# A change to a kernel

A Trainium2 kernel in Tile. Each change is traced through the code before it is run; then its result is given, and at the end why.

## The inputs

From the reference program:

~~~python
D_MODEL = 2048
BATCH = 1
SEQ = 256
DEPTH = 2
EPS = 1e-5
RWKV_HEAD = 64
RWKV_HEADS = D_MODEL // 2 // RWKV_HEAD
RWKV_DIM = RWKV_HEADS * RWKV_HEAD
DECAY_LORA = 64
ICLR_LORA = 64
GATE_LORA = 128
RWKV_LN_EPS = 64e-5
RWKV_PROJ = 3 * RWKV_DIM + DECAY_LORA + ICLR_LORA + GATE_LORA
RWKV_SPLITS = [RWKV_DIM, 2 * RWKV_DIM, 3 * RWKV_DIM, 3 * RWKV_DIM + DECAY_LORA,
               3 * RWKV_DIM + DECAY_LORA + ICLR_LORA]
GDN_HEAD = 128
GDN_HEADS = D_MODEL // 2 // GDN_HEAD
GDN_DIM = GDN_HEADS * GDN_HEAD
GDN_CONV = 4
GDN_CHUNK = 64
GDN_PROJ = 4 * GDN_DIM + 2 * GDN_HEADS
MIX_DIM = RWKV_DIM + GDN_DIM
PROJ_EVEN = RWKV_PROJ + GDN_PROJ
SSM_DINNER = 2 * D_MODEL
SSM_HEAD = 64
SSM_HEADS = SSM_DINNER // SSM_HEAD
SSM_GROUPS = 8
SSM_STATE = 128
SSM_CONV = 4
SSM_CHUNK = 128
SSM_CONV_DIM = SSM_DINNER + 2 * SSM_GROUPS * SSM_STATE
SSM_PROJ = SSM_DINNER + SSM_CONV_DIM + SSM_HEADS
FFN_HIDDEN = ((8 * D_MODEL + 767) // 768) * 256
~~~

The reference program's inputs, by name, type and shape:

~~~text
x: float32 [1, 256, 2048]
c: float32 [1, 2048]
ada_mix_w: float32 [2, 2048, 6144]
ada_mix_b: float32 [2, 6144]
ada_ffn_w: float32 [2, 2048, 6144]
ada_ffn_b: float32 [2, 6144]
hg_w_in: float32 [1, 2048, 7440]
hg_w_out: float32 [1, 2048, 2048]
rwkv_mu: float32 [1, 3328]
rwkv_w0: float32 [1, 1024]
rwkv_w2: float32 [1, 64, 1024]
rwkv_a0: float32 [1, 1024]
rwkv_a2: float32 [1, 64, 1024]
rwkv_g2: float32 [1, 128, 1024]
rwkv_k_k: float32 [1, 1024]
rwkv_k_a: float32 [1, 1024]
rwkv_r_k: float32 [1, 16, 64]
rwkv_ln_w: float32 [1, 1024]
rwkv_ln_b: float32 [1, 1024]
gdn_conv_w: float32 [1, 4, 3072]
gdn_a_log: float32 [1, 8]
gdn_dt_bias: float32 [1, 8]
gdn_norm_w: float32 [1, 128]
ssm_w_in: float32 [1, 2048, 10304]
ssm_conv_w: float32 [1, 4, 6144]
ssm_conv_b: float32 [1, 6144]
ssm_dt_bias: float32 [1, 64]
ssm_a_log: float32 [1, 64]
ssm_d: float32 [1, 64]
ssm_norm_w: float32 [1, 4096]
ssm_w_out: float32 [1, 4096, 2048]
ffn_w1: float32 [2, 2048, 5632]
ffn_w3: float32 [2, 2048, 5632]
ffn_w2: float32 [2, 5632, 2048]
final_norm_w: float32 [2048]
~~~

## The kernel

This version passes the check below. Parts that the changes do not touch are left out, as marked.

~~~python
import math
from contextlib import ExitStack
import numpy as np
import concourse.bass as bass
import concourse.tile as tile
from concourse import mybir
from concourse._compat import with_exitstack
F32 = mybir.dt.float32
F32R = mybir.dt.float32r
AF = mybir.ActivationFunctionType
ALU = mybir.AluOpType
AX = mybir.AxisListType
PSUM = bass.MemoryType.PSUM
DRAM = bass.MemoryType.DRAM
P = 128
T = 256
KT = 16
NH = 44
NHH = 22
EPS = 1e-5
# ... lines 21 to 38 left out
NROW = _n
_CST = [("ident", 128), ("tri", 128), ("gmask", 256), ("lvl8", 64), ("lvl16", 64), ("blk2", 64), ("ones", 64)]
CST = {}
_n = 0
for _k, _w in _CST:
# ... lines 44 to 60 stand in the diff
PARTS = 3
WORK0 = 6
WORK1 = 10
# ... lines 64 to 68 left out
QUEUE = 0.0
# ... lines 70 to 77 left out
def _constants():
# ... lines 79 to 85 left out
    for b in (8, 16):
        for q, j in enumerate(j for j in range(P) if j // b % 2 == 0):
# ... lines 88 to 95 left out
def halves(n):
    return [n] if n <= 8 else [(n + 1) // 2, n // 2]
def spans(n, m):
# ... lines 99 to 105 stand in the diff
                + spans(KT - c, KE) + spans(KT, 16 - KE))
    if phase == "in1":
        return [SLAB1] * KT + halves(KT) * (81 - SLAB1)
    if phase == "out1":
        return halves(KT) * 32
    return [SLABF] * KT + halves(KT) * (2 * NHH - SLABF) + halves(11) * 32 + halves(KT) * 2 * NHH + halves(11) * 32
def _slab(w, n):
    t = _tiles(w)
    return [t[:n, :, k].transpose(1, 0, 2) for k in range(KT)] + list(t[n:])
# ... lines 115 to 126 left out
def prepare(i):
# ... lines 128 to 142 left out
    d["rows"] = np.concatenate([
        i["gdn_a_log"][0], i["gdn_dt_bias"][0], i["ssm_a_log"][0], i["ssm_dt_bias"][0]])[None, :]
    d["cst"] = _constants()
    z = np.zeros((64, 1024), np.float32)
    lora = np.stack([
        np.concatenate([i["rwkv_w2"][0], z], 0),
        np.concatenate([z, i["rwkv_a2"][0]], 0), i["rwkv_g2"][0]], 1)
    d["lora"] = np.ascontiguousarray(lora.reshape(P, 3, 8, P).transpose(2, 0, 1, 3))
    d["crow"] = i["c"]
# ... lines 152 to 166 stand in the diff
                           if b - a <= 4 else [wo[q, :, a:b] for q in m])
    c = CUTS[-2]
    d["out0"] = _stream(sum((cut(range(KM), a, b) for a, b in zip(CUTS, CUTS[1:-1])), [])
                        + cut(range(KM, KE), 0, c) + cut(range(KE), c, KT) + cut(range(KE, 16), 0, KT), "out0")
# ... lines 171 to 175 left out
    order = [w[:, 10240:], np.zeros((2048, 64), np.float32)]
# ... lines 177 to 193 left out
class Clock:
# ... lines 195 to 203 left out
        self.free, self.wr, self.rd, self.alias, self.mark, self.dma = {}, {}, {}, {}, 0.0, 0.0
        self.last = {}
    def at(self, eng):
        return self.free.get(eng, 0.0)
    def since(self, name):
        return max(d.get(name, (0.0,))[0] for d in (self.wr, self.rd))
# ... lines 210 to 212 left out
        for _, k in list(x.ap)[1:]:
# ... lines 214 to 246 left out
                     and x.bass_ap.tensor.name.startswith("bank") for x in list(i.outs) + list(i.ins))
# ... lines 248 to 308 left out
        self.gen, self.after = gen, after
        self.ready, self.done, self.wait, self.running = 0.0, False, None, False
@with_exitstack
def trunk(ctx: ExitStack, tc: tile.TileContext, I, out):
    nc = tc.nc
    clock = Clock()
    V, S, G, PE, SP = (Ordered(tc, e, clock) for e in (nc.vector, nc.scalar, nc.gpsimd, nc.tensor, nc.sync))
    pool = lambda name, bufs=1, **k: ctx.enter_context(tc.tile_pool(name=name, bufs=bufs, **k))
    cp = pool("cp")
    wp = pool("wp")
    mp = pool("mp")
# ... lines 320 to 323 left out
    ET = mybir.EngineType
    def nm(s):
        uid[0] += 1
        return f"{s}_{uid[0]}"
    def mm(out_, lhsT, rhs, start, stop):
        PE.matmul(out_, lhsT, rhs, start=start, stop=stop)
# ... lines 330 to 335 left out
    banks = [pp_.tile([P, 512], F32, name=f"bank{q}") for q in range(8)]
    name_of = lambda t: t.name if hasattr(t, "name") else t.tensor.name
    bname = [name_of(b) for b in banks]
    busy = set()
    mine = [[]]
    def bank(keep=False, spare=SPARE):
        if keep and len(mine) == 1:
            force(lambda: len(busy) < 8 - spare)
        q = min((q for q in range(8) if q not in busy),
                key=lambda q: clock.since(bname[q]))
        busy.add(q)
# ... lines 347 to 354 stand in the diff
        c.running = True
        try:
            c.wait = next(c.gen)
        except StopIteration:
            c.done = True
            chains.remove(c)
        c.running = False
        c.ready = max(clock.mark, c.ready)
        clock.mark = m
        busy.difference_update(mine.pop())
    def blocked(c):
        return c.running or any(not a.done for a in c.after) or (c.wait is not None and not c.wait())
# ... lines 367 to 379 left out
    def spawn(gen, after=()):
        c = Chain(gen, list(after))
        c.ready = clock.at(ET.PE)
        chains.append(c)
        return c
# ... lines 385 to 391 left out
    x_in = tc.tile_pool(name="xin", bufs=1, side="right", reuse_waits="tile")
    x0 = x_in.__enter__().tile([P, KT, T], F32, name="xin")
    cst = cp.tile([P, NCST], F32, name="cst")
    prm = cp.tile([P, NPRM], F32, name="prm")
    rows = cp.tile([P, NROW], F32, name="rows")
    silc = cp.tile([P, 2048], F32, name="silc")
    SP.dma_start(silc, I["crow"].to_broadcast([P, 2048]))
# ... lines 399 to 405 stand in the diff
    h2 = (hhi, hlo)
    def K(name, n=None):
        w = dict(_CST)[name] if n is None else n
        return cst[:, CST[name]:CST[name] + w]
    zeros = cp.tile([P, 1], F32R, name="zeros")
    S.activation(zeros, cst[:, CST["blk2"] + 2:CST["blk2"] + 3], AF.Copy)
    ident, tri = K("ident"), K("tri")
    ones1 = K("ones", 64)
    gmask = cst[:, CST["tri"]:CST["tri"] + 384]
    def prc(name, j=0, n=1):
        return prm[:, COL[name] + j:COL[name] + j + n]
# ... lines 417 to 423 left out
    mod = cp.tile([P, 4, 48], F32, name="mod")
    seq, adaq = [], []
    def pieces(phase):
        r, o = [], 0
        for n in sizes(phase):
            r.append(("w", I[phase][o:o + n * P * P].rearrange("(p f) -> p f", p=P), n))
            o += n * P * P
        return r
    def plan(w, adas):
        a = [r + (e,) for r in adas for e in range(2)]
        adaq.extend(r + (len(seq) + int(DUE * i * len(w) / len(a)),) for i, r in enumerate(a))
        seq.extend(w)
    ada_of = lambda l, qs: [(l, q, n) for q in qs for n in range(16)]
# ... lines 437 to 445 stand in the diff
    plan(wf1[:88], ada_of(3, (2,)))
    plan(wf1[88:], [])
# ... lines 448 to 453 stand in the diff
    after_ada = {}
    adat = [wp.tile([P, 1024], F32, name=f"adat{q}") for q in range(ADAS)]
    aname = [name_of(t) for t in adat]
    adas = []
# ... lines 458 to 473 stand in the diff
        rfree.append(q)
        issue_raw()
    def issue_ada():
        while adaq and len(adas) < ADAS and adaq[0][4] <= st["item"] + EARLY:
            q = next(q for q in range(ADAS) if q not in [a[0] for a in adas])
            if adas and clock.since(aname[q]) > clock.at(ET.PE) + QUEUE:
                return
            adas.append((q,) + adaq.pop(0))
            load_ada(adat[q], *adas[-1][1:5])
    def ada_half(t, l, r, n, e):
        if e == 0:
            sums[l, r, n] = cp.tile([P, 1], F32, tag="adap", name=nm("adap"), bufs=6)
        pt = sums[l, r, n]
        o = mod[:, l, 16 * r + n:16 * r + n + 1] if e else pt
        V.tensor_tensor_reduce(t, t, silc[:, 1024 * e:1024 * (e + 1)], 1.0,
                               pt if e else prc("adab", 48 * l + 16 * r + n), ALU.mult, ALU.add, o)
        if e:
            if r == 1:
                V.tensor_scalar(o, o, 1.0, None, ALU.add)
            known.add((l, r, n))
# ... lines 494 to 507 left out
    def modc(l, r, n):
        while (l, r, n) not in known:
            if not adas:
                q = adaq[0][:4] + (0,)
                adaq[0] = q
                issue_ada()
            take_ada()
        return mod[:, l, 16 * r + n:16 * r + n + 1]
    def split_next():
        while st["item"] < len(seq):
            i = st["item"]
            issue_raw(i)
            force(lambda: st["raw"] > i)
            it, q = seq[i], raws[i]
# ... lines 522 to 533 stand in the diff
                n = (it[2] - st["off"] + 1) // 2
            a, b = st["off"] * P, (st["off"] + n) * P
            hi = wp.tile([P, PIECE * P], F32R, tag="whi", name=nm("whi"), bufs=PARTS)
            lo = wp.tile([P, PIECE * P], F32R, tag="wlo", name=nm("wlo"), bufs=PARTS)
            S.activation(hi[:, :b - a], rawt[q][:, a:b], AF.Copy)
            parts.append((hi, lo, n))
            st["off"] += n
            end = st["off"] == it[2]
            if end:
                st["off"] = 0
                st["item"] += 1
                raws.pop(i)
            lows.append((hi, lo, a, b, q, end))
            return
    def low_parts():
        while lows:
            hi, lo, a, b, q, end = lows.pop(0)
            V.tensor_tensor(lo[:, :b - a], rawt[q][:, a:b], hi[:, :b - a].bitcast(F32), ALU.subtract)
            if end:
# ... lines 553 to 559 stand in the diff
    def prefetch():
        while len(parts) < PARTS - 1 and st["item"] < len(seq):
            split_next()
    def lin_tile(ps, act, kts, first=True, last=True):
        lin_tiles([ps], act, kts, [first], [last])
    def lin_tiles(pss, act, kts, first, last):
        kts = list(kts)
        units = [(ps, kt, f and kt == kts[0], z and kt == kts[-1])
                 for ps, f, z in zip(pss, first, last) for kt in kts]
        while units:
            hi, lo, n = next_piece()
# ... lines 571 to 574 left out
    def next_piece():
        if not parts:
            split_next()
        low_parts()
        piece = parts.pop(0)
        while len(parts) < PARTS - 2 and st["item"] < len(seq):
            split_next()
        return piece
    def products(units, hi, lo, o, act):
        ahi, alo = act
        n = len(units)
        lag = min(LAG, n)
        w = lambda t, i: t[:, (o + i) * P:(o + i + 1) * P]
        for i in range(n + lag):
            if i < n:
                ps, kt, a, z = units[i]
                PE.matmul(ps, w(hi, i), ahi[:, kt, :], start=a, stop=False)
                PE.matmul(ps, w(hi, i), alo[:, kt, :], start=False, stop=False)
            if i >= lag:
                ps, kt, a, z = units[i - lag]
                PE.matmul(ps, w(lo, i - lag), ahi[:, kt, :], start=False, stop=z)
            if i % STEP == STEP - 1 or i == n + lag - 1:
                low_parts()
                issue_raw()
                run()
                if max(clock.at(ET.DVE), clock.at(ET.Activation)) < clock.at(ET.PE) + SOON:
                    prefetch()
                fill_ada()
    def clear(b):
        PE.matmul(b, zeros.to_broadcast([P, P]), zeros.to_broadcast([P, 512]), start=True, stop=False)
    def lin_slab(ps, act, ahead):
# ... lines 606 to 619 stand in the diff
    def rpow(o, ps, n, scale, eps, expo=half_neg):
        t = mp.tile([P, 4], F32, tag="rpow", name=nm("rpow"), bufs=4)
        V.tensor_scalar(t[:, :n], ps, scale, eps, ALU.mult, ALU.add)
        G.tensor_tensor(o, t[:, :n], expo[:, :n], ALU.pow)
    def bcast_tok(rb, rst):
        for n in range(2):
            mm(rb[:, n * P:(n + 1) * P], rst[:, n:n + 1].to_broadcast([P, P]), ident, True, True)
    sqa, todo = {}, {}
    def sum_sq(sq):
        if "a" not in sqa:
            sqa["a"] = cp.tile([P, T], F32, tag="sqacc", name=nm("sqacc"), bufs=1)
            V.tensor_copy(sqa["a"], sq)
        else:
            V.tensor_tensor(sqa["a"], sqa["a"], sq, ALU.add)
    def rstd_x():
        ps = bank(True)
        for n in range(2):
            mm(ps[:, 64 * n:64 * n + 64], sqa["a"][:, n * P:(n + 1) * P], ones1, True, True)
        sqa.pop("a")
        r = cp.tile([P, 2], F32, tag="rstd", name=nm("rstd"), bufs=2)
        rpow(r, ps[:, 0:128:64], 2, 1.0 / 2048, EPS)
        release(ps)
        rb = bank(True)
        bcast_tok(rb, r)
# ... lines 644 to 662 stand in the diff
        ms = range(m, m + len(ps))
        for o, m in zip(ps, ms):
            V.scalar_tensor_tensor(x[:, m, :], o, modc(l, 2, m), x[:, m, :], ALU.mult, ALU.add)
        if nxt is None:
            return
        last = nxt[0] == 4
        for k in sorted(todo):
            if (nxt[0], 1, k) in known:
                todo.pop(k)()
        sq = [mp.tile([P, T], F32, tag="sq", name=nm("sq"), bufs=1) if last else nxt[1][:, m, :] for m in ms]
        for q, m in zip(sq, ms):
# ... lines 674 to 680 left out
    def ffn(l, x, told, tnew):
        pss = [bank(True, 2) for q in range(SLABF // 2)]
# ... lines 683 to 685 left out
        with tc.tile_pool(name=f"ffn{l}", bufs=1, reuse_waits="tile") as fp:
# ... lines 687 to 730 left out
    def fill(pool, mx, name, shape, n, zero=None):
        pool.clear()
        for q in range(n):
            pool.append(mx.tile(shape, F32, name=f"{name}{q}"))
# ... lines 735 to 759 left out
    def tri_inverse(zt, sl):
# ... lines 761 to 770 left out
        for s_ in range(7):
            sh = [64, s_ + 1, 7 - s_]
# ... lines 773 to 832 left out
    def softplus(o, v, n, w):
        a, e, s, q, p = (w.get(n) for _ in range(5))
        V.scalar_tensor_tensor(a, v, -1.0, v, ALU.mult, ALU.max)
        S.activation(e, a, AF.Exp, scale=-1.0)
# ... lines 837 to 842 left out
        for c in (13, 11, 9, 7, 5, 3):
            V.scalar_tensor_tensor(p, p, 1.0 / c, q, ALU.add, ALU.mult)
        V.scalar_tensor_tensor(p, p, 1.0, s, ALU.add, ALU.mult)
# ... lines 846 to 852 stand in the diff
        for (o, src, w, bias), c in zip(items, pads):
            y = ws.get()
            S.activation(c[:, 3:], src, AF.Copy)
            if bias is None:
                S.activation(y, src, AF.Copy, scale=w[3])
# ... lines 858 to 864 stand in the diff
                V.scalar_tensor_tensor(y, c[:, q:q + T], w[q], y, ALU.mult, ALU.add)
            yield
        for o, w, c, y in tl:
            S.activation(c[:, 3:], y, AF.Tanh, scale=0.5)
        yield
        for o, w, c, y in tl:
            V.scalar_tensor_tensor(o, c[:, 3:], 1.0, y, ALU.add, ALU.mult)
        pfree.extend(pads)
# ... lines 873 to 882 stand in the diff
            tp(o[:, c * n:(c + 1) * n], f[0:n, c * P:(c + 1) * P])
        w.put(f)
        return o
    n2 = lambda q: q.rearrange("p (n t) -> p n t", n=2)
    xg, xt = {}, {}
    def open_x(name):
        xg[name] = tc.tile_pool(name=name, bufs=1, side="right", reuse_waits="tile")
        x = xg[name].__enter__().tile([P, KT, T], F32, name=name)
        xt[name] = x
        return x
    def close_x(name):
        xg[name].__exit__(None, None, None)
    def layer0(pss):
        with tc.tile_pool(name="y0", bufs=1, reuse_waits="tile") as yp:
            ymix = yp.tile([P, KT, T], F32, name="ymix0")
            part = yp.tile([P, KE - KM, T], F32, name="part0")
            c = CUTS[-2]
            with tc.tile_pool(name="mi0", bufs=1, reuse_waits="tile") as ip, \
                    tc.tile_pool(name="mx0", bufs=1, reuse_waits="tile") as mx:
                chain_of = mixer0(ymix, mx, ip, pss)
                pss = []
                for a, b in zip(CUTS, CUTS[1:-1]):
                    partial(a, b, ymix, chain_of, pss)
                for m in range(KM, KE, 2):
                    ps = bank(True)
                    both(ps, range(c), True, [True, True])
                    S.activation(part[:, m - KM:m - KM + 2, :], n2(ps), AF.Copy)
                    release(ps)
                drain()
            x = open_x("x0")
            load_x = lambda m: SP.dma_start(x[:, m:m + 4, :], I["xT"][:, m:m + 4, :])
            for m in (0, KM):
                load_x(m)
            t = open_x("t0")
            partial(c, KT, ymix, chain_of, pss)
            for m in (4, KM + 4):
                load_x(m)
            for m in range(KM, 16, 2):
                ps = bank(True)
                both(ps, range(c if m < KE else 0, KT), True, [True, True])
                for b, q in ((pss.pop(0), m - KM), (ps, m)):
                    o = [half(b, i) for i in range(2)]
                    if KM <= q < KE:
                        z = part[:, q - KM:q - KM + 2, :]
                        V.tensor_tensor(z, z, n2(b), ALU.add)
                        o = [z[:, i, :] for i in range(2)]
                    out_tiles(0, q, o, x, (1, t))
                    release(b)
        return x
    def half(b, i):
        return b[:, i * T:(i + 1) * T]
# ... lines 934 to 941 left out
        for kt in range(a, b):
# ... lines 943 to 948 left out
    def mixer0(ymix, mx, ip, pss):
        zt = {b: ip.tile([P, 512], F32, name=f"z{b}") for b in (8, 16)}
# ... lines 951 to 965 left out
        fill(pfree, mx, "pad", [P, T + 3], PADS, lambda q: q[:, 0:3])
        fill(lfree, mx, "lora", [P, 2, P], 2)
        fill(tfree, mx, "thw", [P, 258], 1, lambda q: n2(q)[:, :, 0:1])
        pre = mx.tile([P, 26 + 16 + 8], F32, name="pre0")
        omu, hw0, ha0, hka = pre[:, :26], pre[:, 26:34], pre[:, 34:42], pre[:, 42:50]
        V.tensor_scalar(omu, prc("mu", 0, 26), -1.0, 1.0, ALU.mult, ALU.add)
        V.tensor_scalar(hw0, prc("w0", 0, 8), 0.5, None, ALU.mult)
        V.tensor_scalar(ha0, prc("a0", 0, 8), 0.5, None, ALU.mult)
        V.tensor_scalar(hka, prc("ka", 0, 8), 0.5, None, ALU.mult)
        oka = mx.tile([P, 8], F32, name="oka")
        V.tensor_scalar(oka, prc("ka", 0, 8), -0.5, 1.0, ALU.mult, ALU.add)
# ... lines 977 to 1027 stand in the diff
        return chain_of
    def shift(items):
        pads = yield from take(pfree, len(items))
        for (o, ps, muc, omu), c in zip(items, pads):
            S.activation(c[:, 3:], ps, AF.Copy, scale=prc("mu", muc))
        yield
# ... lines 1034 to 1073 stand in the diff
        mm(pa[:, 0:T], lora[:, 0, :], la, True, True)
        mm(pa[:, T:2 * T], lora[:, 1, :], la, True, True)
        th3 = n2(thw)
        S.activation(th3[:, :, 1:], n2(pa[:, 0:T]), AF.Tanh, scale=0.5, bias=hw0[:, jc])
        S.activation(ta, pa[:, T:2 * T], AF.Tanh, scale=0.5, bias=ha0[:, jc])
        V.tensor_scalar(th3[:, :, 1:], th3[:, :, 1:], 1.0, None, ALU.add)
        for n in range(2):
            V.tensor_tensor_scan(c[:, 129 * n:129 * n + 129], ones1[:, 0:1].to_broadcast([P, 129]),
                                 thw[:, 129 * n:129 * n + 129], 0.0, ALU.mult, ALU.add)
        tfree.append(thw)
        lfree.append(lora)
# ... lines 1085 to 1093 left out
        S.activation(E, cc, AF.Exp, scale=KAPPA)
# ... lines 1095 to 1106 left out
        S.activation(ta, ta, AF.Identity, scale=hka[:, jc], bias=oka[:, jc])
# ... lines 1108 to 1111 left out
        sq = k
        S.activation(sq, k, AF.Square, scale=prc("kk", j))
# ... lines 1114 to 1125 left out
        for n, src in enumerate((v[:, 0:P], v[:, P:T], B[:, 0:P], Kt[:, 0:P])):
# ... lines 1127 to 1146 left out
        U = iv.U
        RS, y = nAT[:, 0:T], nAT[:, T:2 * T]
        bv, g2, S0 = iv.Tm[:, 0:T], iv.Tm[:, T:T + P], iv.Tm[:, T + P:2 * T]
# ... lines 1150 to 1155 left out
        for n in range(2):
            ns = slice(n * P, (n + 1) * P)
            pr = bank()[:, 0:P]
# ... lines 1159 to 1170 left out
            for h in range(2):
                m = 2 * n + h
                S.activation(SA[:, 64 * h:64 * h + 64], pu[:, 64 * h:64 * h + 64], AF.Copy,
                             scale=nrn[:, m:m + 1])
# ... lines 1175 to 1185 left out
            for h in range(2):
                m = 2 * n + h
                o = lambda c: py[c, 64 * h:64 * h + 64]
                ts = slice(n * P + 64 * h, n * P + 64 * h + 64)
# ... lines 1190 to 1207 left out
        V.tensor_tensor(h4(yc), h4(yc), st_[:, 8:12].unsqueeze(2).to_broadcast([P, 4, 64]), ALU.mult)
# ... lines 1209 to 1214 left out
        S.activation(yf, ps_o[:, 0:T], AF.Identity, scale=prc("lnw", j), bias=prc("lnb", j))
        V.tensor_tensor(yf, yf, ps_o[:, T:2 * T], ALU.add)
        pg = bank()
        mm(pg[:, 0:T], g2, lg, True, True)
# ... lines 1219 to 1230 stand in the diff
        V.tensor_tensor(n2(u), p3[:, :, 8:16], rowc("gdt").unsqueeze(1).to_broadcast([P, 2, 8]), ALU.add)
        softplus(sp, u, 16, w)
        S.activation(ea, rowc("gal"), AF.Exp)
        V.scalar_tensor_tensor(n2(gg), n2(sp), -1.0, ea.unsqueeze(1).to_broadcast([P, 2, 8]),
                               ALU.mult, ALU.mult)
        yield
        ps2 = bank()
        mm(ps2[:, 0:16], tri, gg, True, True)
        V.tensor_copy(gcc, ps2[:, 0:16])
        S.activation(egc, gcc, AF.Exp)
        V.tensor_scalar(negc, egc, -1.0, None, ALU.mult)
        yield
        ps3 = bank()
        tp(ps3[0:16, 0:P], gcc)
        row = w.get(P)
        V.tensor_copy(row[0:16, :], ps3[0:16, 0:P])
        scr = dr.tile([16, P], F32, name="gscr")
        yield
        SP.dma_start(scr, row[0:16, :])
        w.end()
        lastr = t("lastr", 8)
        yield
        SP.dma_start(lastr, scr[0:8, P - 1:P].rearrange("h o -> o h").to_broadcast([P, 8]),
                     allow_slow_non_contiguous=True)
        yield
        wse = t("wse", 8)
        V.tensor_tensor(wse, lastr, gcc[:, 0:8], ALU.subtract)
        S.activation(wse, wse, AF.Exp)
# ... lines 1259 to 1268 stand in the diff
        big = sl.big[:, 0:1536].rearrange("p (i q t) -> p i q t", i=2, q=3)
        iv, = yield from take(inverses, 1)
        nAT, R, QK = iv.nAT, sl.a, sl.b
        half = lambda q, i: q[:, i * T:(i + 1) * T]
        st_ = []
        for i in range(2):
# ... lines 1275 to 1277 left out
            E = half(iv.Tm, i)
# ... lines 1279 to 1281 left out
            sq = [half(iv.U, a) for a in range(2)]
# ... lines 1283 to 1285 left out
            for n in range(2):
                S.activation(E[:, n * P:(n + 1) * P], E[:, n * P:(n + 1) * P], AF.Relu, scale=-1.0,
                             bias=gcc[:, 8 * n + h:8 * n + h + 1])
# ... lines 1289 to 1321 left out
            for n in range(2):
                S.activation(R[:, i * T + n * P:i * T + (n + 1) * P], ps_t[:, n * P:(n + 1) * P], AF.Copy,
                             scale=ivk[:, n:n + 1])
# ... lines 1325 to 1329 left out
        U = iv.U
# ... lines 1331 to 1408 left out
    def layer1(x, told):
        pss = [bank(True, 2) for q in range(4)]
# ... lines 1411 to 1413 left out
        with tc.tile_pool(name="y1", bufs=1, reuse_waits="tile") as yp:
            ymix = yp.tile([P, 32, T], F32, name="ymix1")
            with tc.tile_pool(name="mx1", bufs=1, reuse_waits="tile") as mx:
# ... lines 1417 to 1426 left out
            with tc.tile_pool(name="yo1", bufs=1, reuse_waits="tile") as fp:
# ... lines 1428 to 1436 left out
    def mixer1(ymix, mx, pss):
# ... lines 1438 to 1461 left out
        def gate_end(g):
# ... lines 1463 to 1482 left out
            rb = bank()
# ... lines 1484 to 1488 left out
        for g in range(8):
            if g >= 2:
                force(lambda: ssd[g - 2].done)
            cv = [ssd[g - 1] if g else prev]
            bc, xs = t("bc", 512, 2), t("xs", 1024, 2)
            for i2 in range(3):
                if pss:
                    ps = pss.pop(0)
                else:
                    ps = bank(True)
                    for i in range(2):
                        lin_tile(ps[:, i * T:(i + 1) * T], h2, range(KT))
                dst = xs[:, (i2 - 1) * 512:i2 * 512] if i2 else bc
                its = []
                for i in range(2):
# ... lines 1504 to 1510 stand in the diff
        force(lambda: all(c.done for c in ends[:4]))
# ... lines 1512 to 1518 stand in the diff
        V.tensor_tensor(n2(u), n2(ps[:, 0:128]), rowc("sdt").unsqueeze(1).to_broadcast([P, 2, 64]), ALU.add)
        softplus(dt, u, 128, w)
        S.activation(ea, rowc("sal"), AF.Exp)
        V.scalar_tensor_tensor(n2(a), n2(dt), -1.0, ea.unsqueeze(1).to_broadcast([P, 2, 64]),
# ... lines 1523 to 1525 left out
        ps2 = bank()
        mm(ps2[:, 0:128], tri, a, True, True)
        mm(ps2[:, 128:192], K("ones", 1).to_broadcast([P, P]), a[:, 0:64], True, True)
        V.tensor_copy(ac, ps2[:, 0:128])
# ... lines 1530 to 1538 left out
    def ssd_group(g, bT, cT, xs, pre, t, ymix, zs):
# ... lines 1540 to 1563 left out
        ps = bank()
# ... lines 1565 to 1573 left out
        for n in range(2):
            for h in range(8):
                q = n * 8 + h
                S.activation(M[:, q * P:(q + 1) * P], M[:, q * P:(q + 1) * P], AF.Relu, scale=-1.0,
                             bias=ac[:, 64 * n + 8 * g + h:64 * n + 8 * g + h + 1])
# ... lines 1579 to 1584 left out
        S.activation(state, pst, AF.Copy, scale=0.5)
# ... lines 1586 to 1596 left out
        for i2 in range(2):
            psy = bank(True)
            for i in range(2):
                for n in range(2):
# ... lines 1601 to 1606 left out
                    if n == 1:
                        for e in range(2):
                            h = 4 * i2 + 2 * i + e
                            o = psy[64 * e:64 * e + 64, i * T + P:i * T + 2 * P]
                            mm(o, state[:, h * 64:(h + 1) * 64], ce[:, h * P:(h + 1) * P], False, True)
                if i == 0:
                    yield
            for i in range(2):
                q = 2 * i2 + i
                o, y = xs[:, q * T:(q + 1) * T], ymix[:, 4 * g + q, :]
                V.scalar_tensor_tensor(o, o, sd2[:, q:q + 1], psy[:, i * T:(i + 1) * T], ALU.mult, ALU.add)
# ... lines 1618 to 1645 stand in the diff
    rb = rstd_x()
    for q in range(4):
        o = x[:, 4 * q:4 * q + 4, :]
        V.tensor_tensor(o, o, rb[:, 0:T].unsqueeze(1).to_broadcast([P, 4, T]), ALU.mult)
        SP.dma_start(out[:, 4 * q:4 * q + 4, :], o)
    close_x("x0")
def kernel(**inputs):
    import concourse.bacc as bacc
    from concourse.bass_utils import run_bass_kernel_spmd
# ... lines 1655 to 1663 left out
~~~

## The check

Each version is built for the chip and then run in the instruction-level simulator with its race detector on. The run must end, and the outputs must be finite and agree with the reference within bounds. A version can fail by a data race, a semaphore race, a deadlock, NaN or inf, wrong values, a read of memory that it has not written, or a refusal by the build. The simulator fills memory that was never written with NaN and refuses most reads of bytes that still belong to an earlier tile. Tile gives a tile its slot at its first write; tiles of one tag take their slots in the order in which the code first writes them, while other ready work may be reordered; a deadlock over slots is found when the kernel is built.

## Change 1, to the kernel above

~~~diff
--- before.py
+++ after.py
@@ -44,17 +44,31 @@
     CST[_k] = _n
     _n += _w
 NCST = _n
-ORDER0 = [(q[0], int(q[1:])) for q in "r0 r1 g0 r2 z0 r3 g1 r4 z1 r5 g2 r6 r7 g3 z2 z3".split()]
+ORDER0 = [(q[0], int(q[1:])) for q in "r0 r1 z0 g0 r2 r3 g1 r4 z1 r5 g2 r6 r7 g3 z2 z3".split()]
 LATENCY = 4.0
 _AT = {q: i + (0.5 if q[0] == "z" else LATENCY) for i, q in enumerate(k + str(j) for k, j in ORDER0)}
 YORDER0 = sorted(range(KT), key=lambda q: _AT[f"r{q}"] if q < 8 else max(_AT[f"g{q // 2 - 4}"], _AT[f"z{q // 2 - 4}"]))
 CUTS = [0, 9, 12, 16]
+FIRST0 = "gates v0 la lg r0 k0 r1 k1 v1 V0 Q0 K0 z0 z1".split()
+def _names0():
+    out = list(FIRST0)
+    for k, j in ORDER0:
+        if k == "r":
+            q = [f"{z}{j}" for z in "rkv"]
+        elif k == "g":
+            q = [f"{z}{h}" for h in (2 * j, 2 * j + 1) for z in "QKV"]
+        else:
+            q = [f"z{2 * j}", f"z{2 * j + 1}"]
+        out += [z for z in q if z not in out]
+    return out
+NAMES0 = _names0()
 KE = 14
 KM = 8
-SLAB0, SLAB1, SLABF = 8, 7, 8
+SLAB0, SLAB1, SLABF = len(FIRST0), 7, 8
 STEP = 1
 LAG = 4
 SOON = 1000.0
+INI = 6
 RAW = 5
 PIECE = 8
 LEAD = 2
@@ -99,7 +113,7 @@
     return [2 * n] * (m // 2) if n <= 4 else halves(n) * m
 def sizes(phase):
     if phase == "in0":
-        return [SLAB0] * KT + halves(KT) * (59 - SLAB0)
+        return halves(SLAB0) * KT + halves(KT) * (59 - SLAB0)
     if phase == "out0":
         c = CUTS[-2]
         return (sum((spans(b - a, KM) for a, b in zip(CUTS, CUTS[1:-1])), []) + spans(c, KE - KM)
@@ -152,15 +166,17 @@
     ada = np.stack([i[n][l].T for l in range(2) for n in ("ada_mix_w", "ada_ffn_w")])
     d["ada"] = np.ascontiguousarray(ada.reshape(4, 48, P, 2, 1024).transpose(0, 1, 3, 2, 4))
     w = i["hg_w_in"][0]
-    order = [w[:, 7424:7440], np.zeros((2048, P - 16), np.float32), w[:, 3072:3328]]
-    for k, j in ORDER0:
-        if k == "r":
-            order += [w[:, 1024 * q + P * j:1024 * q + P * (j + 1)] for q in range(3)]
-        elif k == "g":
-            order += [w[:, 3328 + 1024 * q + P * h:3328 + 1024 * q + P * (h + 1)]
-                      for h in (2 * j, 2 * j + 1) for q in range(3)]
+    at = {"r": 0, "k": 1024, "v": 2048, "Q": 3328, "K": 3328 + 1024, "V": 3328 + 2048, "z": 3328 + 3072}
+    order = []
+    for q in NAMES0:
+        if q == "gates":
+            order += [w[:, 7424:7440], np.zeros((2048, P - 16), np.float32)]
+        elif q in ("la", "lg"):
+            o = 3072 + P * (q == "lg")
+            order.append(w[:, o:o + P])
         else:
-            order.append(w[:, 3328 + 3072 + 256 * j:3328 + 3072 + 256 * (j + 1)])
+            o = at[q[0]] + P * int(q[1:])
+            order.append(w[:, o:o + P])
     d["in0"] = _stream(_slab(np.concatenate(order, 1), SLAB0), "in0")
     wo = _tiles(i["hg_w_out"][0])[:, :, YORDER0]
     cut = lambda m, a, b: ([np.concatenate([wo[q, :, a:b], wo[q + 1, :, a:b]], 1) for q in m[::2]]
@@ -347,8 +363,14 @@
         if not keep:
             mine[-1].append(q)
         return banks[q]
-    def release(t):
-        busy.discard(next(q for q in range(8) if banks[q] is t))
+    def release(*ts):
+        for t in ts:
+            if isinstance(t, list):
+                t[1] -= 1
+                if t[1]:
+                    continue
+                t = t[0]
+            busy.discard(next(q for q in range(8) if banks[q] is t))
     def step(c):
         mine.append([])
         m, clock.mark = clock.mark, 0.0
@@ -399,7 +421,6 @@
     S.dma_start(x0, I["xT"])
     S.dma_start(cst, I["cst"])
     S.dma_start(prm, I["prm"])
-    S.dma_start(rows, I["rows"].to_broadcast([P, NROW]))
     S.activation(silc, silc, AF.Silu)
     hhi = cp.tile([P, KT, T], F32R, name="hhi")
     hlo = cp.tile([P, KT, T], F32R, name="hlo")
@@ -437,9 +458,9 @@
     w0, wf1 = pieces("in0"), pieces("ffn1")
     for n in range(KT + 1):
         if n < KT:
-            seq.extend(("a", 0, r, n, e) for r in (1, 0) for e in range(2))
+            seq.extend(("a", 0, r, n) for r in (1, 0))
         if n > 0:
-            seq.append(w0.pop(0))
+            seq.extend(w0.pop(0) for _ in halves(SLAB0))
     plan(w0 + pieces("out0"), ada_of(0, (2,)) + ada_of(1, (1, 0)))
     plan(pieces("ffn0"), ada_of(1, (2,)) + ada_of(2, (1, 0, 2)))
     plan(pieces("in1") + pieces("out1"), ada_of(3, (1, 0)))
@@ -448,6 +469,11 @@
     rawt = [wp.tile([P, 1024], F32, name=f"raw{q}") for q in range(RAW)]
     rname = [name_of(t) for t in rawt]
     rfree = list(range(RAW))
+    ini = ExitStack()
+    inip = ini.enter_context(tc.tile_pool(name="ini", bufs=1, reuse_waits="tile"))
+    init = [inip.tile([P, 2, 1024], F32, name=f"ini{q}") for q in range(INI)]
+    iname = [name_of(t) for t in init]
+    ifree = list(range(INI))
     st = {"raw": 0, "item": 0, "off": 0}
     lows = []
     raws, parts, known, sums = {}, [], set(), {}
@@ -458,16 +484,20 @@
     def load_ada(t, l, r, n, e):
         SP.dma_start(t, I["ada"][l, 16 * r + n, e])
     def issue_raw(upto=-1):
-        while st["raw"] < len(seq) and rfree:
-            q = min(rfree, key=lambda q: clock.since(rname[q]))
-            if st["raw"] > upto and clock.since(rname[q]) > clock.at(ET.PE) + QUEUE:
+        while st["raw"] < len(seq):
+            it = seq[st["raw"]]
+            free, names = (rfree, rname) if it[0] == "w" else (ifree, iname)
+            if not free:
                 return
-            rfree.remove(q)
-            it = seq[st["raw"]]
+            q = min(free, key=lambda q: clock.since(names[q]))
+            if st["raw"] > upto and clock.since(names[q]) > clock.at(ET.PE) + QUEUE:
+                return
+            free.remove(q)
             if it[0] == "w":
                 SP.dma_start(rawt[q][:, :it[2] * P], it[1])
             else:
-                load_ada(rawt[q], *it[1:])
+                l, r, n = it[1:]
+                SP.dma_start(init[q], I["ada"][l, 16 * r + n].rearrange("e p f -> p e f"))
             raws[st["raw"]] = q
             st["raw"] += 1
     def free_raw(q):
@@ -522,12 +552,18 @@
             if it[0] == "a":
                 raws.pop(i)
                 st["item"] += 1
-                ada_half(rawt[q], *it[1:])
-                free_raw(q)
-                if it[4]:
-                    hook(it[1:4])
-                    if not after_ada:
-                        hook()
+                l, r, n = it[1:]
+                t = init[q].rearrange("p e f -> p (e f)")
+                o = mod[:, l, 16 * r + n:16 * r + n + 1]
+                V.tensor_tensor_reduce(t, t, silc, 1.0, prc("adab", 48 * l + 16 * r + n), ALU.mult, ALU.add, o)
+                if r == 1:
+                    V.tensor_scalar(o, o, 1.0, None, ALU.add)
+                known.add((l, r, n))
+                ifree.append(q)
+                issue_raw()
+                hook(it[1:4])
+                if not after_ada:
+                    hook()
                 continue
             n = min(PIECE, it[2] - st["off"])
             if 0 < it[2] - st["off"] - n < PIECE // 2:
@@ -553,7 +589,7 @@
                 free_raw(q)
     hooks = []
     def hook(row=None):
-        while len(hooks) > (row is not None):
+        while hooks:
             hooks.pop(0)()
         if row in after_ada:
             hooks.append(after_ada.pop(row))
@@ -606,14 +642,17 @@
         last = {name_of(p): i for i, p in enumerate(ps)}
         for q in last:
             clear(banks[bname.index(q)])
+        n = LEAD + 1
         for kt in range(KT):
-            for k in range(LEAD + 1 if kt == 0 else 1):
-                k = kt + LEAD if kt else k
-                if k < KT:
-                    ahead(k)
-            hi, lo, n = next_piece()
-            products([(p, kt, False, kt == KT - 1 and last[name_of(p)] == i) for i, p in enumerate(ps)],
-                     hi, lo, 0, act)
+            for k in range(n + 1) if kt == 0 else (kt + n,):
+                for i, q in enumerate((k, k - 1)):
+                    if 0 <= q < KT:
+                        ahead(q, i)
+            units = [(p, kt, False, kt == KT - 1 and last[name_of(p)] == i) for i, p in enumerate(ps)]
+            while units:
+                hi, lo, w = next_piece()
+                products(units[:w], hi, lo, 0, act)
+                del units[:w]
     def split(hi, lo, src):
         S.activation(hi, src, AF.Copy)
         V.tensor_tensor(lo, src, hi.bitcast(F32), ALU.subtract)
@@ -644,19 +683,22 @@
         return rb
     def scaled(l, t, x, kt):
         S.activation(t[:, kt, :], x[:, kt, :], AF.Copy, scale=modc(l, 1, kt))
-    def shifted(l, u, kt):
+    def shifted(l, u, kt, stage):
         sh = modc(l, 0, kt)
-        S.activation(hhi[:, kt, :], u, AF.Identity, bias=sh)
-        V.scalar_tensor_tensor(hlo[:, kt, :], u, sh, hhi[:, kt, :].bitcast(F32), ALU.add, ALU.subtract)
+        if stage == 0:
+            S.activation(hhi[:, kt, :], u, AF.Identity, bias=sh)
+        else:
+            V.scalar_tensor_tensor(hlo[:, kt, :], u, sh, hhi[:, kt, :].bitcast(F32), ALU.add, ALU.subtract)
     def norm_mod(l, t):
         rb = rstd_x()
         t = xt[t]
-        def ahead(kt):
-            if kt in todo:
-                todo.pop(kt)()
-            V.tensor_tensor(t[:, kt, :], t[:, kt, :], rb[:, :T], ALU.mult)
-            shifted(l, t[:, kt, :], kt)
-            if kt == KT - 1:
+        def ahead(kt, stage):
+            if stage == 0:
+                if kt in todo:
+                    todo.pop(kt)()
+                V.tensor_tensor(t[:, kt, :], t[:, kt, :], rb[:, :T], ALU.mult)
+            shifted(l, t[:, kt, :], kt, stage)
+            if stage and kt == KT - 1:
                 release(rb)
         return ahead
     def out_tiles(l, m, ps, x, nxt=None):
@@ -846,7 +888,7 @@
         V.tensor_scalar(p, p, 2.0, None, ALU.mult)
         V.scalar_tensor_tensor(o, v, 0.0, p, ALU.max, ALU.add)
         w.put(a, e, s, q, p)
-    def conv_silu(ps, items):
+    def conv_silu(rel, items):
         pads = yield from take(pfree, len(items))
         ws = yield from claim(len(items))
         tl = []
@@ -858,7 +900,7 @@
             else:
                 S.activation(y, src, AF.Identity, scale=w[3], bias=bias)
             tl.append((o, w, c, y))
-        release(ps)
+        release(*rel)
         yield
         for o, w, c, y in tl:
             for q in range(3):
@@ -873,10 +915,10 @@
         ws.end()
     def taps(wname, i, n):
         return [prc(wname, q * n + i) for q in range(4)]
-    def tok_major(ps, n, w):
+    def tok_major(ps, n, w, rel):
         f = w.get()
         S.activation(f[0:n, :], ps[0:n, 0:T], AF.Copy)
-        release(ps)
+        release(*rel)
         yield
         o = bank()
         for c in range(2):
@@ -977,51 +1019,49 @@
         def lin(ps):
             lin_tile(ps, h2, range(KT))
         g0 = {"done": set(), "gate": set()}
-        gates = spawn(gdn_gates(mx, pss.pop(0), g0))
-        ps = pss.pop(0)
+        def sums(*names):
+            got, rel, b, n = [], [], None, 0
+            for q in names:
+                if q in pre_:
+                    ap, share = pre_.pop(q)
+                    got.append(ap)
+                    rel.append(share)
+                    continue
+                if n % 2 == 0:
+                    b = bank(True)
+                    rel.append(b)
+                o = half(b, n % 2)
+                lin(o)
+                got.append(o)
+                n += 1
+            return got, rel
+        pre_ = pss
+        gates = spawn(gdn_gates(mx, *sums("gates"), g0))
         la = mx.tile([P, T], F32, name="la")
         lg = mx.tile([P, T], F32, name="lg")
-        low = spawn(low_rank(ps, omu, la, lg))
+        low = spawn(low_rank(*sums("la", "lg"), omu, la, lg))
         chain_of = {q: [] for q in range(KT)}
         for kind, j in ORDER0:
             if kind == "r":
                 force(lambda: lfree)
                 lora = lfree.pop(0)
                 SP.dma_start(lora, I["lora"][j, :, 0:2])
-                if pss:
-                    ps = pss.pop(0)
-                else:
-                    ps = bank(True)
-                    lin(ps[:, 0:T])
-                    lin(ps[:, T:2 * T])
-                if pss:
-                    ps2 = pss.pop(0)
-                else:
-                    ps2 = bank(True)
-                    lin(ps2[:, 0:T])
-                c = spawn(rwkv_pair(j, ps, ps2, la, lg, lora, (omu, hw0, ha0, hka, oka), mx, ip, zt,
-                                    ymix), after=[low])
+                c = spawn(rwkv_pair(j, *sums(f"r{j}", f"k{j}", f"v{j}"), la, lg, lora, (omu, hw0, ha0, hka, oka),
+                                    mx, ip, zt, ymix), after=[low])
                 ys = [j]
             elif kind == "g":
                 own = []
                 got = spawn(gdn_slot(own))
                 cv = [gates, got]
-                for i in range(2):
-                    h = 2 * j + i
-                    ps = bank(True)
-                    lin(ps[:, 0:T])
-                    lin(ps[:, T:2 * T])
-                    cv.append(spawn(gdn_conv(ps, own, i, [(0, T, 8 + h), (1, 0, h)]), after=[got]))
-                    ps2 = bank(True)
-                    lin(ps2[:, 0:T])
-                    cv.append(spawn(gdn_conv(ps2, own, i, [(2, 0, 16 + h)]), after=[got]))
+                for h in (2 * j, 2 * j + 1):
+                    (q, k), rel = sums(f"Q{h}", f"K{h}")
+                    cv.append(spawn(gdn_conv(own, h % 2, [(0, k, 8 + h), (1, q, h)], rel), after=[got]))
+                    (v,), rel = sums(f"V{h}")
+                    cv.append(spawn(gdn_conv(own, h % 2, [(2, v, 16 + h)], rel), after=[got]))
                 c = spawn(gdn_pair(j, own, g0, mx, ip, zt, ymix), after=cv)
                 ys = [8 + 2 * j, 9 + 2 * j]
             else:
-                ps = bank(True)
-                for i in range(2):
-                    lin(ps[:, i * T:(i + 1) * T])
-                c = spawn(z_gate(j, ps, g0, ymix))
+                c = spawn(z_gate(j, *sums(f"z{2 * j}", f"z{2 * j + 1}"), g0, ymix))
                 ys = [8 + 2 * j, 9 + 2 * j]
             for q in ys:
                 chain_of[q].append(c)
@@ -1034,40 +1074,38 @@
         for (o, ps, muc, omu), c in zip(items, pads):
             V.scalar_tensor_tensor(o, ps, omu[:, muc:muc + 1], c[:, 2:2 + T], ALU.mult, ALU.add)
         pfree.extend(pads)
-    def low_rank(ps, omu, la, lg):
-        yield from shift([(la, ps[:, 0:T], 24, omu), (lg, ps[:, T:2 * T], 25, omu)])
-        release(ps)
+    def low_rank(src, rel, omu, la, lg):
+        yield from shift([(la, src[0], 24, omu), (lg, src[1], 25, omu)])
+        release(*rel)
         yield
         S.activation(la[0:64, :], la[0:64, :], AF.Tanh)
         S.activation(lg, lg, AF.Tanh, scale=0.5)
         V.tensor_scalar(lg, lg, 0.5, 0.5, ALU.mult, ALU.add)
-    def z_gate(j, ps, g0, ymix):
+    def z_gate(j, src, rel, g0, ymix):
         ws = yield from claim(2)
         th = [ws.get() for _ in range(2)]
         for i in range(2):
-            S.activation(th[i], ps[:, i * T:(i + 1) * T], AF.Tanh, scale=0.5)
+            S.activation(th[i], src[i], AF.Tanh, scale=0.5)
         yield
         for i in range(2):
             h = 2 * j + i
             y = ymix[:, 8 + h, :]
             z = th[i] if h in g0["done"] else y
-            V.scalar_tensor_tensor(z, th[i], 1.0, ps[:, i * T:(i + 1) * T], ALU.add, ALU.mult)
+            V.scalar_tensor_tensor(z, th[i], 1.0, src[i], ALU.add, ALU.mult)
             if h in g0["done"]:
                 V.tensor_tensor(y, y, z, ALU.mult)
             else:
                 g0["gate"].add(h)
-        release(ps)
+        release(*rel)
         ws.end()
-    def rwkv_pair(j, ps, ps2, la, lg, lora, hp, mx, ip, zt, ymix):
+    def rwkv_pair(j, src, rel, la, lg, lora, hp, mx, ip, zt, ymix):
         omu, hw0, ha0, hka, oka = hp
         jc = slice(j, j + 1)
         sl, = yield from take(slots, 1)
         r, k, v, ta = (sl.big[:, q * T:(q + 1) * T] for q in range(4))
         cc, c = (sl.big[:, 4 * T + 258 * q:4 * T + 258 * (q + 1)] for q in range(2))
-        yield from shift([(r, ps[:, 0:T], j, omu), (k, ps[:, T:2 * T], 8 + j, omu),
-                          (v, ps2[:, 0:T], 16 + j, omu)])
-        release(ps)
-        release(ps2)
+        yield from shift([(r, src[0], j, omu), (k, src[1], 8 + j, omu), (v, src[2], 16 + j, omu)])
+        release(*rel)
         yield
         thw, = yield from take(tfree, 1)
         pa = bank()
@@ -1219,12 +1257,12 @@
         V.tensor_tensor(ymix[:, j, :], yf, pg[:, 0:T], ALU.mult)
         slots.append(sl)
         inverses.append(iv)
-    def gdn_gates(mx, pr, g0):
+    def gdn_gates(mx, src, rel, g0):
         t = lambda s, n=16: mx.tile([P, n], F32, name="gg" + s)
         beta, gg, gcc, egc, negc = t("be"), t("g"), t("gcc"), t("egc"), t("negc")
         u, sp, ea = t("u"), t("sp"), t("ea", 8)
         w = yield from claim(6)
-        ps = yield from tok_major(pr, 16, w)
+        ps = yield from tok_major(src[0], 16, w, rel)
         p3 = n2(ps[:, 0:32])
         S.activation(n2(beta), p3[:, :, 0:8], AF.Tanh, scale=0.5)
         V.tensor_scalar(beta, beta, 0.5, 0.5, ALU.mult, ALU.add)
@@ -1259,10 +1297,9 @@
         g0["g"] = beta, gcc, egc, negc, wse, scr
     def gdn_slot(own):
         own += yield from take(slots, 1)
-    def gdn_conv(ps, own, i, parts):
+    def gdn_conv(own, i, parts, rel):
         q = own[0].big[:, 0:1536].rearrange("p (i q t) -> p i q t", i=2, q=3)[:, i]
-        yield from conv_silu(ps, [(q[:, a, :], ps[:, o:o + T], taps("gcw", c, 24), None)
-                                  for a, o, c in parts])
+        yield from conv_silu(rel, [(q[:, a, :], src, taps("gcw", c, 24), None) for a, src, c in parts])
     def gdn_pair(j, own, g0, mx, ip, zt, ymix):
         beta, gcc, egc, negc, wse, scr = g0["g"]
         sl = own[0]
@@ -1504,7 +1541,7 @@
                     c = 4 * g + 2 * i2 - 2 + i if i2 else 32 + 8 * i + g
                     its.append((dst[:, i * T:(i + 1) * T], ps[:, i * T:(i + 1) * T],
                                 taps("scw", c, 48), prc("scb", c)))
-                cv.append(spawn(conv_silu(ps, its)))
+                cv.append(spawn(conv_silu([ps], its)))
             ssd.append(spawn(ssd_group(g, bc[:, 0:T], bc[:, T:2 * T], xs, pre + [scr], t, ymix, zs), after=cv))
             ends.append(spawn(gate_end(g), after=ends[g - 2:g - 1] + [ssd[g]]))
             gate(g)
@@ -1512,7 +1549,7 @@
     def ssd_steps(pr, pre, scr):
         hdt, ac, wsd = pre
         w = yield from claim(9)
-        ps = yield from tok_major(pr, 64, w)
+        ps = yield from tok_major(pr, 64, w, [pr])
         u, dt, a, b = (w.get() for _ in range(4))
         row = b[:, P:T]
         ea, u, dt, a = u[:, P:P + 64], u[:, 0:P], dt[:, 0:P], a[:, 0:P]
@@ -1618,28 +1655,43 @@
                 V.tensor_tensor(y, y, o, ALU.mult)
             release(psy)
             yield
+    t0 = open_x("tin")
+    pq = bank(True)
     for kt in range(KT):
-        sq = mp.tile([P, T], F32, tag="sq", name=nm("sq"), bufs=1)
-        S.activation(sq, x0[:, kt, :], AF.Square)
-        sum_sq(sq)
-    rb0 = rstd_x()
-    t0 = open_x("tin")
+        S.activation(t0[:, kt, :], x0[:, kt, :], AF.Square)
+    for n in range(2):
+        for kt in range(KT):
+            mm(pq[:, 64 * n:64 * n + 64], t0[:, kt, n * P:(n + 1) * P], ones1, kt == 0, kt == KT - 1)
+    r0 = cp.tile([P, 2], F32, tag="rstd", name=nm("rstd"), bufs=2)
+    rpow(r0, pq[:, 0:128:64], 2, 1.0 / 2048, EPS)
+    release(pq)
+    pq = bank(True)
+    bcast_tok(pq, r0)
+    rb0 = inip.tile([P, T], F32, name="rb0")
+    S.activation(rb0, pq[:, 0:T], AF.Copy)
+    release(pq)
+    S.dma_start(rows, I["rows"].to_broadcast([P, NROW]))
+    for kt in range(KT):
+        G.tensor_tensor(x0[:, kt, :], x0[:, kt, :], rb0, ALU.mult)
     def first(kt):
         def f():
-            scaled(0, t0, x0, kt)
-            V.tensor_tensor(t0[:, kt, :], t0[:, kt, :], rb0[:, :T], ALU.mult)
+            u = t0[:, kt, :]
+            S.activation(u, x0[:, kt, :], AF.Identity, scale=modc(0, 1, kt), bias=modc(0, 0, kt))
+            S.activation(hhi[:, kt, :], u, AF.Copy)
+            G.tensor_tensor(hlo[:, kt, :], u, hhi[:, kt, :].bitcast(F32), ALU.subtract)
         return f
     for kt in range(KT):
-        after_ada[(0, 1, kt)] = first(kt)
-        after_ada[(0, 0, kt)] = (lambda kt: lambda: shifted(0, t0[:, kt, :], kt))(kt)
-    pss = [bank(True, 2) for q in range(5)]
-    lin_slab([pss[0][:, 0:T], pss[1][:, 0:T], pss[1][:, T:2 * T], pss[2][:, 0:T], pss[2][:, T:2 * T],
-              pss[3][:, 0:T], pss[4][:, 0:T], pss[4][:, T:2 * T]], h2,
-             lambda kt: None)
-    release(rb0)
+        after_ada[(0, 0, kt)] = first(kt)
+    pss, pre_ = [bank(True, 1) for q in range(SLAB0 // 2)], {}
+    for i, q in enumerate(FIRST0):
+        if i % 2 == 0:
+            share = [pss[i // 2], 2]
+        pre_[q] = (pss[i // 2][:, i % 2 * T:(i % 2 + 1) * T], share)
+    lin_slab([pre_[q][0] for q in FIRST0], h2, lambda kt, stage: None)
+    ini.close()
     close_x("tin")
     x_in.__exit__(None, None, None)
-    x = layer0(pss)
+    x = layer0(pre_)
     ffn(1, x, "t0", "t0b")
     layer1(x, "t0b")
     ffn(3, x, "t1", None)
~~~

### Trace

**Step 1. The hunks in order.**
- ORDER0 moves z0 ahead of g0. FIRST0 and NAMES0 are new; SLAB0 goes 8 → 14; INI = 6.
- `sizes("in0")` gives `halves(14) * KT`; the host order of `w` follows NAMES0.
- `release` takes several banks, or lists `[bank, count]`.
- The `rows` DMA moves later.
- `seq` holds whole ada rows and two weight pieces per kt. A pool `ini` has six [P,2,1024] tiles; `issue_raw` and `split_next` serve them.
- `hook` drains fully. `lin_slab` loops over pieces and calls `ahead(k, stage)`.
- `conv_silu`, `tok_major`, `low_rank`, `z_gate`, `rwkv_pair`, `gdn_gates` and `gdn_conv` take `src`/`rel`.
- The opening norm is rewritten: squares in `t0`, sums on PE, `rb0` in SBUF, GpSimd work in `first`. Seven slab banks are used.

**Step 2. Does the weight stream match its consumers?** FIRST0 has 14 names. The total is gates, la, lg (3), r/k/v (24), Q/K/V (24) and z (8) = 59, which equals 14 + 45 in `sizes`. After the slab the list adds nothing for r0, r1 or z0, then Q1 K1 V1 for g0, then r2 k2 v2. `sums("Q1","K1")` followed by `sums("V1")` consumes that order. Columns: z{h} sits at 6400 + 128h, as the old 256-wide block; la is at 3072 and lg at 3200. `(0, k, 8 + h), (1, q, h)` equals the old offsets T and 0. `_stream` is left out; it already had to cut [P,16,P] blocks for `halves(KT)`.

**Step 3. Pieces and slab trips.** halves(14) = [7,7], so a raw tile takes 7·128 = 896 of 1024 columns and PIECE = 8 needs no further cut. `w0.pop(0) for _ in halves(SLAB0)` takes two per kt, 32 in all. In `lin_slab`, trip kt = 0 has 14 units: `units[:7]`, delete, `units[:7]`. Unit 6 (r1) and unit 7 (k1) share a bank across the cut. `last` is computed over all of `ps`, so stop falls on unit 7 only. Each bank is cleared over 512 columns by `clear` with start=True, and every later product has start=False, so both halves accumulate onto zeros with their bits set. By the Trainium skill's page on PSUM a `first_mm` would erase bank-wide bits; none comes between.

**Step 4. Is hhi/hlo ready for each kt?** Main slab: row (0,0,0) queues `first(0)`; row (0,1,1) runs it through `while hooks`; the weight pieces of kt 0 come after row (0,0,1). Middle: row (0,1,8) runs `first(7)` before w7. Last: row (0,0,15) queues `first(15)`, `after_ada` is then empty, and `hook()` runs it before w15. Both modc values are known by then, since `known.add` precedes the hook. For `norm_mod`, n = 3: trip 0 gives stage 0 for 0..3 and stage 1 for 0..2; trip 1 gives (4,0),(3,1); trip 12 gives (15,0),(14,1); trip 13 gives (15,1) and releases rb; trips 14 and 15 give nothing. Every stage precedes its product.

**Step 5. The ada rows.** The source [2,P,1024] is permuted to [P,2,1024], matching `init[q]`; flattened it is [P,2048], matching `silc`. The bias goes in once as the initial value. Can six slots stall? An ada slot returns through `ifree.append(q)` at once after its read is emitted. A raw slot returns in `low_parts`, which `next_piece` calls each time, with at most a few lows pending against RAW = 5. `issue_raw(i)` does not stop on the clock while raw ≤ i. The next DMA into a slot is a tracked WAR.

**Step 6. The opening norm.** All squares go to `t0`. The sums run n outer and kt inner, so columns 0:64 finish before columns 64:128 start. The second start=True clears bits of the bank, not data, and the first group is closed. `rpow` reads columns 0 and 64. `pq` is released, taken again and written by `bcast_tok`, then copied to `rb0`. GpSimd's multiplies read only `x0` and `rb0`, both SBUF, so its lack of a PSUM port does not matter there. `first` overwrites `t0[:,kt]` after the matmuls have read it, a tracked dependency. layer0 reloads x from `I["xT"]`, so scaling `x0` in place loses nothing.

**Step 7. Is G writing `hlo` legal?** It is an SBUF subtract of F32 inputs, same shapes, with output in the tile's dtype. VectorE wrote the same tile before. The `hlo` dtype line is left out; its partner is F32R. The Trainium skill does not say that GpSimd may not write it. This remains the least supported operand.

**Step 8. Banks.** Seven are taken with spare 1: the seventh sees busy = 6 < 7. After the slab one bank is free. gates, low, r0, r1, z0 and g0's first convs are spawned without taking a bank; the first `bank(True)` is for Q1 and forces. Counts: gates/v0, la/lg, r0/k0, r1/k1, v1/V0, Q0/K0, z0/z1, each 2. gates drops one share and then needs one bank, which is free. low frees its bank; r0 frees r0/k0 and the rest of gates/v0; r1 frees r1/k1. Could the rest hang? v1/V0 and Q0/K0 wait for g0's slot, which comes from a finished rwkv pair at the latest. z0/z1 wait for a claim that gates returns with `w.end()`, and gates needs no bank of theirs. No cycle shows; SPARE and the slot count are left out.

**Step 9. Shares and names.** rel for r0 holds the same list twice and decrements 2→0. `sums` inside mixer0 is local, so `ada_half` still sees the dict. layer1 passes `[ps]` and `[pr]`. z0 before g0 takes the `g0["gate"].add(h)` branch; the consumer in gdn_pair is left out, but the branch is an existing protocol. The out-projection follows through YORDER0, built from the same ORDER0 on host and in the kernel.

**Step 10. Space and pools.** `ini` adds 48 KiB + 1 KiB on the left. Roughly: hhi/hlo 32, silc 8, raw 20, whi/wlo 24, adat some 8, small tables near 8, xin and tin 32, ini 49, about 181 of 208 KiB. `ini` closes before y0, mi0 and mx0 open, with every ada row of `seq` consumed by then. tin closes before xin, right side in LIFO order. `rows` is written before gdn_gates reads it, on a tracked dependency.

**Step 11. Weighing.** No fault follows from the printed lines. The riskiest new access is the seven-bank slab with shared banks, closed by `t[1] -= 1; if t[1]: continue`, which frees a bank only after both readers. Next come the GpSimd write into `hlo` and the unseen SPARE. A pass is forecast.

Verdict before the run: it passes the check (chance of passing: 80 in 100).

### Result

The version passed the check.

## Why change 1 passed

A near version read memory that it had not written, or went out of bounds:

~~~text
RuntimeError: Attempt to read data for sbuf tensor hhi_90 (id: 11) accessed memory that's uninitialized
~~~

From that version to this one:

~~~diff
--- before.py
+++ after.py
@@ -590,5 +590,5 @@
     hooks = []
     def hook(row=None):
-        while len(hooks) > (row is not None):
+        while hooks:
             hooks.pop(0)()
         if row in after_ada:
~~~

The easiest place to break was the order between `first(kt)`, which alone writes `hhi[:, kt, :]` in the opening, and the first product that reads it. The change registers one hook per kt, `after_ada[(0, 0, kt)] = first(kt)`; the old code registered two.

`seq` puts rows (1, 1) and (0, 1) before the two weight pieces of kt 0. With `while hooks`, row (0, 0, 0) queues `first(0)` and row (0, 1, 1) runs it, ahead of those pieces.

With the near version's `while len(hooks) > (row is not None)`, one entry stays queued. Row (0, 1, 1) finds length 1 and pops nothing, and row (0, 0, 1) appends `first(1)`. The pieces of kt 0 are then multiplied with `hhi` unwritten, because `first(0)` would be popped only at row (0, 1, 2). That fits the message, which names `hhi_90` as uninitialized; the exact reader is likely the first product of kt 0.

In the kernel before the change the same test was safe. Rows (0, 1, kt) and (0, 0, kt) each queued a hook, so `shifted` for kt 0 was popped at row (0, 0, 1), before its piece. The rule that decides is the checker's: no read by a matmul of memory never written.

On a chip. No chip run of this version is shown, and a pass in the simulator leaves that open.

The trace in hindsight. Step 4 decided it: it ran the hook queue for the first, a middle and the last kt, and closed it with `while hooks`. It did not say that the old condition would fail with one hook per kt, and step 11 ranked the shared banks as the riskiest access instead. One statement in step 7 is false: the `hlo` dtype line is not left out. It stands as context in the diff, `hlo = cp.tile([P, KT, T], F32R, name="hlo")`, so the output dtype could be read as F32R. Recounted: 59 names, 32 slab pieces, `ahead` finished at trip 13, and 181 KiB from the rough terms.

The run settles for the simulator the GpSimd write into the F32R tile `hlo`, and the bank waits of step 8. Step 8 reasoned without the slot count and `SPARE`; step 9 took the gate branch's consumer on trust; step 10 estimated `adat` and the small tables.

To carry over. When a change merges two deferred callbacks per item into one, replay the queue by hand for the first item: a drain rule that leaves one entry behind may have relied on the second callback to push the first out before its reader.
